# Forward pass of a multi-stage transformer with mLSTM, attention and retrieved experts

A Trainium2 kernel in raw Bass, and a series of changes to it. Each change is traced through the code, then its result is given.

The kernel unrolls a list, `STAGES`, and each engine runs its own part of every stage; `enter` waits on `stage_done`, which four drains raise per stage. Weight tiles stream through the three slots of `W`, loaded by the sync queue and released by PE through `tile_used`, while results land in PSUM banks that ACT and DVE empty. Most semaphore counts within a stage are a base taken from `running` plus an offset, given by `at(st, name, n)`. In `gather`, Pool fetches expert rows into `UROWS` and `VROWS`, DVE forms dot products and `WEIGHTS`, ACT scales `ident` into `DIAG`, and PE accumulates `DIAG` times `VROWS`. The semaphores `dots_ready`, `gelu_ready`, `weights_ready`, `diag_ready` and `mix_free` tie that chain together over eight ring slots.

## The inputs

The reference program's inputs, by name, type and shape:

~~~text
x: float32 [1, 256, 1024]
c: float32 [1, 1024]
ada_w: float32 [2, 1024, 6144]
ada_b: float32 [2, 6144]
norm_mix_g: float32 [2, 1024]
norm_ffn_g: float32 [2, 1024]
ma_w_in: float32 [1, 1024, 3088]
ma_conv_w: float32 [1, 4, 1024]
ma_b_if: float32 [1, 16]
ma_hnorm_g: float32 [1, 8, 128]
ma_w_out: float32 [1, 1024, 1024]
kv_ada_w: float32 [1024, 2048]
kv_ada_b: float32 [2048]
kv_norm_g: float32 [1024]
kv_w: float32 [1024, 2048]
k_norm_g: float32 [64]
sb_w_q: float32 [1, 1024, 1024]
sb_q_norm_g: float32 [1, 64]
sb_w_out: float32 [1, 1024, 1024]
peer_w_q: float32 [2, 1024, 2048]
peer_sub_keys: float32 [2, 2, 128, 128]
peer_u: float32 [2, 16384, 1024]
peer_v: float32 [2, 16384, 1024]
p_2: float32 [2, 1, 256, 256]
positions_2: int32 [1, 256]
g_ffn1_2: float32 [2, 1024]
g_mix_2: float32 [2, 1024]
g_ffn2_2: float32 [2, 1024]
g_ple_2: float32 [2, 1024]
ffn1_w_in_2: float32 [2, 1024, 5632]
ffn1_w_out_2: float32 [2, 2816, 1024]
ffn2_w_in_2: float32 [2, 1024, 5632]
ffn2_w_out_2: float32 [2, 2816, 1024]
ple_w_proj_2: float32 [2, 256, 1024]
ple_w_gate_2: float32 [2, 1024, 1024]
mla_w_in_2: float32 [1, 1024, 800]
mla_g_q_lat_2: float32 [1, 512]
mla_w_uq_2: float32 [1, 512, 1536]
mla_g_kv_lat_2: float32 [1, 256]
mla_w_ukv_2: float32 [1, 256, 2048]
mla_g_qn_2: float32 [1, 96]
mla_g_kn_2: float32 [1, 96]
mla_w_o_2: float32 [1, 1024, 1024]
fox_w_in_2: float32 [1, 1024, 3088]
fox_b_f_2: float32 [1, 16]
fox_g_qn_2: float32 [1, 64]
fox_g_kn_2: float32 [1, 64]
fox_w_o_2: float32 [1, 1024, 1024]
~~~

## The kernel

This version passes the check below. Parts that the changes do not touch are left out, as marked.

~~~python
import math
from contextlib import ExitStack
import numpy as np
import concourse.bass as bass
from concourse import mybir
F32 = mybir.dt.float32
I32 = mybir.dt.int32
U32 = mybir.dt.uint32
ALU = mybir.AluOpType
ACT = mybir.ActivationFunctionType
AX = mybir.AxisListType
P = 128
S = 256
NT = S // P
D = 1024
KD = D // P
TW = 512
EPS = 1e-6
HUGE = 3.0e38
MH, MQK, MV = 8, 64, 128
SH, SD = 16, 64
PH, PK, PTOP = 8, 128, 16
PSLOTS = PH * PTOP
FF = 2816
FB = FF // P
AH = 16
MLA_Q, MLA_KV, NOPE, ROPE, AV = 512, 256, 64, 32, 64
MLA_D = NOPE + ROPE
FOX_D = 64
HG = 4
RING = 3
SLOT = KD * TW
BATCH = 8
def build(nc, d):
    ctx = ExitStack()
    with ctx:
        def sb(name, shape, dt=F32):
            return ctx.enter_context(nc.sbuf_tensor("sb_" + name, shape, dt))
        def sem(name):
            return ctx.enter_context(nc.semaphore(name))
        X = sb("x", [P, NT, D])
        H = sb("h", [P, NT, D])
        XT = sb("xT", [P, KD, S])
        MOD = sb("mod", [P, 6 * D])
        KVMOD = sb("kvmod", [P, 2 * D])
        GAIN = sb("gain", [P, 2, D])
        W = sb("w", [P, RING, SLOT])
        CB = sb("cb", [P, KD, P])
# ... lines 49 to 67 left out
        ARENA = 20480
        A = sb("arena", [P, ARENA])
        PS = ctx.enter_context(nc.psum_tensor("ps", [P, 8, TW], F32))
        def part(start, *shape):
            n = int(np.prod(shape))
            assert start + n <= ARENA, (start, shape)
            v = A[:, start:start + n]
            if len(shape) == 2:
                v = v.rearrange("p (a b) -> p a b", b=shape[1])
            elif len(shape) == 3:
                v = v.rearrange("p (a b c) -> p a b c", b=shape[1], c=shape[2])
            elif len(shape) == 4:
                v = v.rearrange("p (a b c e) -> p a b c e", b=shape[1], c=shape[2], e=shape[3])
            return v
        def wslot(pos, kc, width):
            return W[:, pos % RING, 0:kc * width].rearrange("p (k n) -> p k n", n=width)
        STAGES = []
        def stage(kind, **kw):
            kw["kind"] = kind
            kw["n"] = len(STAGES)
            STAGES.append(kw)
        gains = []
        def norm(src, width, gain, shift=None, scale=None, dst=None):
            gains.append((gain, width))
            stage("norm", src=src, width=width, gain=len(gains) - 1, shift=shift, scale=scale,
                  dst=dst or (lambda t: H[:, t, 0:width]))
        def turn(jobs):
            stage("turn", jobs=jobs)
        def linear(name, kc, tiles, width, out):
            stage("linear", weights=name, kc=kc, tiles=tiles, width=width, out=out)
        def headnorm(src, heads, hd, gain, factor=1.0, times=None):
            gains.append((gain, heads * hd if times else hd))
            stage("headnorm", src=src, heads=heads, hd=hd, gain=len(gains) - 1, factor=factor, times=times)
        def model_norm(gain, shift=None, scale=None):
            norm(lambda t: X[:, t, :], D, gain, shift, scale)
        def mod(i):
            return MOD[:, i * D:(i + 1) * D]
        def copy_to(dst, width=TW):
            return lambda t, j: ("copy", dst[:, t, j * width:(j + 1) * width])
        def residual(gate):
            return lambda t, j: ("residual", X[:, t, j * TW:(j + 1) * TW],
                                 None if gate is None else gate[:, j * TW:(j + 1) * TW])
# ... lines 110 to 116 left out
        def ffn(name, gain):
            model_norm(gain)
            stage("ffn", weights=name)
        stage("ada", weights="ada_w0", bias="ada_b0", tiles=12, dst=MOD, scales=(1, 4))
        model_norm("norm_mix_g0", mod(0), mod(1))
        m_qk, m_conv = part(0, 8, S), part(2048, 8, S)
        m_v = part(4096, NT, MH, MV + 1)
        m_o = part(6160, NT, D)
        m_h = part(8208, NT, D)
        stage("linearT", weights="ma_w_qk", tiles=2, dst=m_qk)
        stage("linear", weights="ma_w_vo", kc=KD, tiles=4, width=TW,
              out=lambda t, j: ("copy by ACT", m_v[:, t, 4 * j:4 * j + 4, 0:MV]) if j < 2
              else ("sigmoid", m_o[:, t, (j - 2) * TW:(j - 1) * TW]))
        stage("gates", weights="ma_w_g", groups=2, m=MH)
        stage("conv")
        stage("mlstm")
        headnorm(m_h, MH, MV, "ma_hnorm_g", times=m_o)
        turn([(lambda t, k: m_h[:, t, k * P:(k + 1) * P], KD, P, XT)])
        linear("ma_w_out", KD, 2, TW, residual(mod(2)))
        peer(0)
        stage("ada", weights="ada_w1", bias="ada_b1", tiles=12, dst=MOD, scales=(1, 4))
# ... lines 138 to 153 left out
        def embed(i):
            model_norm(f"g_ple{i}")
            e_g, e_p = part(0, NT, D), part(2048, NT, 256)
            linear(f"ple_gate{i}", KD, 2, TW, lambda t, j: ("sigmoid", e_g[:, t, j * TW:(j + 1) * TW]))
            stage("fetch", name=f"p{i}", dst=e_p)
            turn([(lambda t, k: e_p[:, t, k * P:(k + 1) * P], 2, P, XT)])
            linear(f"ple_proj{i}", 2, 2, TW,
                   lambda t, j: ("residual", X[:, t, j * TW:(j + 1) * TW], e_g[:, t, j * TW:(j + 1) * TW]))
# ... lines 162 to 187 left out
        f_z = part(0, NT, 3 * D)
        f_qT, f_kT = part(6144, AH, S), part(10240, AH, S)
        linear("fox_w_in", KD, 6, TW, copy_to(f_z))
        stage("gates", weights="fox_w_g", groups=1, m=AH)
        headnorm(f_z[:, :, 0:D], AH, FOX_D, "fox_g_qn", factor=FOX_D ** -0.5)
        headnorm(f_z[:, :, D:2 * D], AH, FOX_D, "fox_g_kn")
        turn([(lambda t, h: f_z[:, t, h * FOX_D:(h + 1) * FOX_D], AH, FOX_D, f_qT),
              (lambda t, h: f_z[:, t, D + h * FOX_D:D + (h + 1) * FOX_D], AH, FOX_D, f_kT)])
        stage("softmax", qT=f_qT, kT=f_kT, dk=FOX_D, decay=True, work=14336,
              v=lambda s, h: f_z[:, s, 2 * D + h * FOX_D:2 * D + (h + 1) * FOX_D])
        turn([(lambda t, k: H[:, t, k * P:(k + 1) * P], KD, P, XT)])
        linear("fox_w_o", KD, 2, TW, residual(None))
        ffn("ffn2_1", "g_ffn2_1")
        embed(1)
        stage_done = sem("stage_done")
        consts_ready = sem("consts_ready")
        inputs_loaded = sem("inputs_loaded")
        gain_loaded = [sem("gain_loaded0"), sem("gain_loaded1")]
        bias_loaded = sem("bias_loaded")
        fetched = sem("fetched")
        stored = sem("stored")
        w_loaded = [sem(f"w_loaded{q}") for q in range(RING)]
        tile_used = sem("tile_used")
        names = ["bank_ready", "bank_free0", "bank_free1", "rms_ready", "h_ready", "sq_ready", "sum_ready",
# ... lines 212 to 220 left out
        SEM = {n: sem(n) for n in names}
        u_loaded = [sem(f"u_loaded{q}") for q in range(BATCH)]
        v_loaded = [sem(f"v_loaded{q}") for q in range(BATCH)]
        BANK_PAIRS = 3
        def counts(st):
# ... lines 226 to 258 left out
            elif k == "stick":
                n = SH // HG
                c = dict(scores_ready=n, soft_ready=n, log_in=n, between_ready=n, exponent_ready=n, exp_ready=n,
                         probs_ready=n, pv_ready=n, pv_taken=n)
            elif k == "softmax":
                n = AH // HG
                c = dict(scores_ready=n, max_ready=n, exp_ready=n, probsT_ready=3 * n, probsT_taken0=2 * n,
                         probsT_taken1=n, pv_ready=n, pv_taken=n)
            elif k == "ffn":
                c = dict(gu_ready=FB, hidden_silu=FB, hidden_ready=FB, mixed=1)
            elif k == "rope":
                c = dict(angles_ready=1, sines_ready=1)
            return c
        base = []
        running = {n: 0 for n in names}
        running.update(sines_ready=1, angles_ready=1)
        tiles_before = 0
        gathers_before = 0
        norms_before = 0
        ada_before = fetch_before = 0
        for st in STAGES:
            base.append(dict(running))
            for n_, v_ in counts(st).items():
                running[n_] += v_
            st["tile0"] = tiles_before
            tiles_before += {"ada": st.get("tiles", 0), "linear": st.get("tiles", 0),
                             "linearT": st.get("tiles", 0), "gates": 1, "subkeys": 1,
                             "ffn": FB}.get(st["kind"], 0)
            st["gather0"] = gathers_before
            gathers_before += st["kind"] == "gather"
            st["ada0"] = ada_before
            ada_before += st["kind"] == "ada"
            st["fetch0"] = fetch_before
            fetch_before += st["kind"] == "fetch"
        def at(st, name, n=0):
            return base[st["n"]][name] + n
        def enter(eng, st):
            if st["n"]:
                eng.wait_ge(stage_done, 4 * st["n"])
        def leave(eng):
            eng.drain().then_inc(stage_done, 1)
        def w_wait(eng, pos, lap=0):
            eng.wait_ge(w_loaded[pos % RING], (lap + pos // RING + 1) * 16)
        QUERY = part(0, 16, S)
        SCORE = part(4096, NT, 16, PK)
        CAND = part(8192, NT, PH, PTOP * PTOP)
        TOPV = part(12288, NT, PH, 2, PTOP)
        TOPI = part(12800, NT, PH, 2, PTOP).bitcast(U32)
        TOPIF = part(13312, NT, PH, 2, PTOP)
        BESTV = part(13824, NT, PH, PTOP)
        BESTI = part(14080, NT, PH * PTOP).bitcast(U32)
        BROW = part(14336, NT, PH * PTOP).bitcast(U32)
        BCOL = part(14592, NT, PH * PTOP).bitcast(U32)
        BROWF = part(14848, NT, PH * PTOP)
        BCOLF = part(15104, NT, PH * PTOP)
        HOT = part(0, PH, PTOP, PTOP)
        EXPROW = part(15360, NT, PH * PTOP)
        EXPCOL = part(15616, NT, PH * PTOP)
        PSUMS = part(15872, NT * PH)
        GATE = part(20224, NT, PSLOTS)
        EXPERT = part(19968, NT, PSLOTS).bitcast(I32)
        UROWS = part(0, BATCH, D)
        VROWS = part(8192, BATCH, D)
        DIAG = part(16384, BATCH, P)
        PEER_SMALL = part(18432, 256)
        DOTS = PEER_SMALL[:, 0:16].rearrange("p (a b) -> p a b", a=2)
        GELU = PEER_SMALL[:, 16:32].rearrange("p (a b) -> p a b", a=2)
        WEIGHTS = PEER_SMALL[:, 32:48].rearrange("p (a b) -> p a b", a=2)
        STAGED = part(18720, 2, PTOP).bitcast(I32)
        R0 = 10256
        g_i = A[0:16, R0:R0 + S]
        g_f = A[0:16, R0 + S:R0 + 2 * S]
        g_t = A[0:16, R0 + 2 * S:R0 + 3 * S]
        g_e = A[0:16, R0 + 3 * S:R0 + 4 * S]
        g_b = A[0:16, R0 + 4 * S:R0 + 5 * S]
        g_r = A[0:16, R0 + 5 * S:R0 + 6 * S]
        g_m = A[0:16, R0 + 6 * S:R0 + 7 * S]
        g_floor = A[0:16, R0 + 7 * S:R0 + 8 * S]
        m_rT = part(R0 + 8 * S, NT, MH)
        m_floor = part(R0 + 8 * S + 16, NT, MH)
        m_den = part(R0 + 8 * S + 32, 8)
        m_w = part(R0 + 8 * S + 64, 2, 3 * P)
# ... lines 341 to 351 left out
        def soft_bufs(st):
            w = st["work"]
            return A[:, w:w + 3 * TW], A[:, w + 3 * TW:w + 6 * TW]
        def soft_small(st):
            return small[:, 0:2 * HG], small[:, 16:16 + 2 * HG], small[:, 32:32 + 2 * HG]
        def head_square(st):
            n = st["heads"] * st["hd"]
            return H[:, :, :] if n <= D else part(11840, NT, n)
        def heads_of(src, t, n):
            return src[:, t, 0:n]
        f_gate = part(0, RING, S)
# ... lines 363 to 381 left out
        def _(sp):
            sp.dma_start(X[:, :, :], d["x"]).then_inc(inputs_loaded, 16)
            def load(st, name, j, pos, lap, floats):
                sp.wait_ge(tile_used, lap * RING + pos + 1)
                src = d[name][j] if isinstance(j, int) else \
                    d[name][bass.ds(j, 1)].rearrange("a p n -> (a p) n")
                sp.dma_start(W[:, pos % RING, 0:floats], src).then_inc(w_loaded[pos % RING], 16)
            for st in STAGES:
                k, pos = st["kind"], st["tile0"]
# ... lines 391 to 403 left out
                elif k == "ffn":
# ... lines 405 to 408 left out
                    for j in range(laps * RING, FB):
                        load(st, st["weights"], j, pos + j, 0, 3 * D)
            sp.wait_ge(stage_done, 4 * len(STAGES))
            sp.dma_start(d["out"], X[:, :, :]).then_inc(stored, 16)
            sp.wait_ge(stored, 16)
# ... lines 414 to 435 left out
            def gather(st):
                u_dram, v_dram = d[f"peer_u{st['layer']}"], d[f"peer_v{st['layer']}"]
                n0 = st["gather0"] * NT * PSLOTS
                def claim(name, count):
                    pool.wait_ge(SEM[name], count)
                    pool.sem_inc(SEM["claimed"], 1)
                def fetch(t, i, e):
                    m = n0 + t * PSLOTS + i * PTOP
                    pool.tensor_copy(STAGED[:, e, :], EXPERT[:, t, bass.ds(i * PTOP, PTOP)]
                                     ).then_inc(SEM["indices_staged"], 1)
                    claim("indices_staged", at(st, "indices_staged", t * PH + 1) + i)
                    for ab in range(2):
                        for ring, table, free, loaded in ((UROWS, u_dram, "expert_free", u_loaded),
                                                          (VROWS, v_dram, "mix_free", v_loaded)):
                            for q in range(BATCH):
                                claim(free, m + ab * BATCH + q + 1)
                                pool.indirect_dma_start(
                                    ring[:, q, :], None, table,
                                    bass.IndirectOffsetOnAxis(ap=STAGED[:, e, ab * BATCH + q:ab * BATCH + q + 1],
                                                              axis=0)).then_inc(loaded[q], 16)
                for t in range(NT):
                    with pool.Fori(0, PH // 2) as i:
                        for e in range(2):
                            fetch(t, i * 2 + e, e)
# ... lines 460 to 464 left out
        def used(pos, lap=0):
            return RING + pos + 1 + lap * RING
        @block.tensor
        def _(pe):
            mm, tr = nc.tensor.matmul, nc.tensor.transpose
            pe.wait_ge(consts_ready, 1)
            pe.drain().then_inc(tile_used, RING)
            def tile_product(st, lhs, kc, width, q, lap, free):
                pos = st["tile0"] + q
                w_wait(pe, pos, lap)
                w = wslot(pos, kc, width)
                for t in range(NT):
                    if free:
                        pe.wait_ge(SEM[f"bank_free{t}"], at(st, f"bank_free{t}", q - RING + 1) + lap * RING)
                    for k in range(kc):
                        ins = mm(PS[:, 2 * (q % RING) + t, 0:width], lhs(k, t), w[:, k, :],
                                 start=k == 0, stop=k == kc - 1)
                    ins.then_inc(SEM["bank_ready"] if t == 0 else tile_used, 1)
            def linear(st):
                kc, width, tiles = st["kc"], st["width"], st["tiles"]
                for j in range(tiles):
                    tile_product(st, lambda k, t: XT[:, k, t * P:(t + 1) * P], kc, width, j, 0, j >= RING)
            def ada(st):
                if st["n"] == 0:
                    pe.wait_ge(SEM["angles_ready"], 0 + 1)
                def one(q, lap, free):
                    pos = st["tile0"] + q
# ... lines 492 to 508 left out
            def linearT(st):
                for j in range(st["tiles"]):
# ... lines 511 to 513 left out
                    for b in range(4):
# ... lines 515 to 517 left out
                        for k in range(KD):
                            ins = mm(PS[:, n % 8, 0:S], w[:, k, b * P:(b + 1) * P], XT[:, k, :],
                                     start=k == 0, stop=k == KD - 1)
                        ins.then_inc(SEM["bank_ready"] if b < 3 else tile_used, 1)
            def gates(st):
                w_wait(pe, st["tile0"])
# ... lines 524 to 576 left out
            def subkeys(st):
                w_wait(pe, st["tile0"])
                w = wslot(st["tile0"], 2, PK)
                for t in range(NT):
                    for b in range(16):
                        ins = mm(PS[:, t * 4 + b // 4, (b % 4) * P:(b % 4 + 1) * P],
                                 QUERY[:, b, t * P:(t + 1) * P], w[:, b % 2, :], start=True, stop=True)
                        if b % 4 == 3:
                            ins.then_inc(tile_used if t * 4 + b // 4 == 7 else SEM["bank_ready"], 1)
            def gather(st):
                for b in range(4):
                    mm(PS[:, b, :], zrow[:, 0:P], zrow[:, :], start=True, stop=False, skip_group_check=True)
                m0 = st["gather0"] * NT * PSLOTS
                for t in range(NT):
                    with pe.Fori(0, PH) as i:
                        for ab in range(2):
                            for q in range(BATCH):
                                n = t * PSLOTS + ab * BATCH + q
                                pe.wait_ge(v_loaded[q], 16 * ((m0 + n) // BATCH + 1) + 32 * i)
                                pe.wait_ge(SEM["diag_ready"], at(st, "diag_ready", n + 1) + PTOP * i)
                                for c in range(2):
                                    ins = mm(PS[:, 2 * t + c, :], DIAG[:, q, :], VROWS[:, q, c * TW:(c + 1) * TW],
                                             start=False, stop=False, skip_group_check=True)
                                ins.then_inc(SEM["mix_free"], 1)
                for b in range(4):
                    ins = mm(PS[:, b, :], zrow[:, 0:P], zrow[:, :], start=False, stop=True, skip_group_check=True)
                ins.then_inc(SEM["mixed"], 1)
            def stick(st):
                qT, kT, v = st["qT"], st["kT"], st["v"]
                for g in range(SH // HG):
                    for h in range(HG):
                        hh = g * HG + h
# ... lines 609 to 664 left out
            def ffn(st):
                pos = st["tile0"]
                for b in range(4):
                    mm(PS[:, 4 + b, :], zrow[:, 0:P], zrow[:, :], start=True, stop=False, skip_group_check=True)
                def gate_up(q, lap):
                    w_wait(pe, pos + q, lap)
                    w = W[:, (pos + q) % RING, 0:2 * D].rearrange("p (a k n) -> p a k n", a=2, n=P)
                    for a in range(2):
                        for k in range(KD):
                            ins = mm(PS[:, q % RING, a * S:(a + 1) * S], w[:, a, k, :], XT[:, k, :],
                                     start=k == 0, stop=k == KD - 1)
                    ins.then_inc(SEM["gu_ready"], 1)
                def down(q, lap):
                    pe.wait_ge(SEM["hidden_ready"], at(st, "hidden_ready", q + 1) + lap * RING)
                    w = W[:, (pos + q) % RING, 2 * D:3 * D]
                    for t in range(NT):
                        for c in range(2):
                            ins = mm(PS[:, 4 + 2 * t + c, :], f_hidden[:, q % RING, t * P:(t + 1) * P],
                                     w[:, c * TW:(c + 1) * TW], start=False, stop=False, skip_group_check=True)
                    ins.then_inc(tile_used, 1)
                gate_up(0, 0)
                laps = (FB - 1) // RING
                with pe.Fori(0, laps) as i:
                    for q in range(RING):
                        gate_up(q + 1, i)
                        down(q, i)
                for q in range(laps * RING, FB - 1):
                    gate_up(q + 1, 0)
                    down(q, 0)
                down(FB - 1, 0)
                for b in range(4):
                    ins = mm(PS[:, 4 + b, :], zrow[:, 0:P], zrow[:, :], start=False, stop=True, skip_group_check=True)
                ins.then_inc(SEM["mixed"], 1)
# ... lines 698 to 706 left out
        def _(act):
            f = nc.scalar.activation
            def load_gain(n):
                name, width = gains[n]
                act.dma_start(GAIN[:, n % 2, 0:width], d[name].partition_broadcast(P)).then_inc(gain_loaded[n % 2], 16)
            act.dma_start(ccol[:, :], d["c"]).then_inc(bias_loaded, 16)
            act.dma_start(bias8[0:MH, :], d["ma_b_if"]).then_inc(inputs_loaded, 16)
            act.dma_start(bias16[:, :], d["fox_b_f"]).then_inc(inputs_loaded, 16)
            act.dma_start(m_cw, d["conv_w"]).then_inc(inputs_loaded, 16)
            act.dma_start(posi[:, :], d["positions"]).then_inc(inputs_loaded, 16)
            act.dma_start(r_freq, d["rope_freq"].partition_broadcast(P)).then_inc(rope_loaded, 16)
            load_gain(0)
            act.wait_ge(bias_loaded, 16)
            f(ccol[:, :], ccol[:, :], ACT.Silu).then_inc(SEM["sines_ready"], 1)
            def linear(st):
                for j in range(st["tiles"]):
                    for t in range(NT):
                        what, dst, *_ = st["out"](t, j)
                        if what in ("sigmoid", "copy by ACT") or (what == "copy" and t == 0):
                            if t == 0:
                                act.wait_ge(SEM["bank_ready"], at(st, "bank_ready", j + 1))
                            else:
                                act.wait_ge(tile_used, used(st["tile0"] + j))
                            src = PS[:, 2 * (j % RING) + t, 0:st["width"]]
                            if len(dst.shape) == 3:
                                src = src.rearrange("p (a b) -> p a b", b=dst.shape[2])
                            f(dst, src, ACT.Sigmoid if what == "sigmoid" else ACT.Copy
                              ).then_inc(SEM[f"bank_free{t}"], 1)
            def linearT(st):
                for n in range(0, 4 * st["tiles"], 2):
                    act.wait_ge(SEM["bank_ready"], at(st, "bank_ready", 3 * (n // 4) + n % 4 + 1))
                    f(st["dst"][:, n, :], PS[:, n % 8, 0:S], ACT.Copy).then_inc(SEM["turned_taken0"], 1)
            def log_sigmoid_in(m, pre, a, e):
                f(a[0:m, :], pre[0:m, :], ACT.Abs)
                act.drain()
                f(e[0:m, :], a[0:m, :], ACT.Exp, scale=-1.0)
                act.drain()
                f(e[0:m, :], e[0:m, :], ACT.Ln, bias=1.0).then_inc(SEM["log_out"], 1)
            def gates(st):
                act.wait_ge(inputs_loaded, 16 * 5)
                act.wait_ge(tile_used, used(st["tile0"]))
                if st["groups"] == 2:
                    f(g_i[0:MH, :], PS[0:MH, 0, 0:S], ACT.Identity, bias=bias8[0:MH, 0:1])
                    f(g_f[0:MH, :], PS[0:MH, 1, 0:S], ACT.Identity, bias=bias8[0:MH, 1:2])
                    act.drain().then_inc(SEM["gates_in"], 1)
                    log_sigmoid_in(MH, g_f, g_t, g_e)
                    act.wait_ge(SEM["rowsT_ready"], at(st, "rowsT_ready", 1))
                    f(m_floor, PS[:, 3, 0:NT * MH].rearrange("p (a b) -> p a b", b=MH), ACT.Exp
                      ).then_inc(SEM["floor_ready"], 1)
                else:
                    f(fx, PS[0:AH, 0, 0:S], ACT.Identity, bias=bias16[:, 0:1])
                    act.drain().then_inc(SEM["gates_in"], 1)
                    log_sigmoid_in(AH, fx, f_l, f_e)
            def taken(st, jobs):
                n = 0
                for _, chunks, width, dst in jobs:
                    for t in range(NT):
                        for c0 in range(0, chunks, 4):
                            if n % 2 == 0:
                                c1 = min(c0 + 4, chunks)
                                act.wait_ge(SEM["turned"], at(st, "turned", n + 1))
                                f(dst[0:width, c0:c1, t * P:(t + 1) * P],
                                  PS[0:width, n % 8, 0:(c1 - c0) * P].rearrange("p (a b) -> p a b", b=P),
                                  ACT.Copy).then_inc(SEM["turned_taken0"], 1)
                            n += 1
            def norm(st):
# ... lines 773 to 799 left out
            def mlstm(st):
                for h in range(MH):
                    act.wait_ge(SEM["exponent_ready"], at(st, "exponent_ready", h + 1))
                    f(m_w[:, h % 2, :], m_w[:, h % 2, :], ACT.Exp).then_inc(SEM["exp_ready"], 1)
            def subkeys(st):
                for t in range(NT):
                    for b in range(0, 4, 2):
                        n = t * 4 + b
                        act.wait_ge(SEM["bank_ready"], at(st, "bank_ready", n + 1))
                        f(SCORE[:, t, 4 * b:4 * b + 4, :], PS[:, n, :].rearrange("p (a b) -> p a b", b=P), ACT.Copy)
            def topk(st):
                act.wait_ge(SEM["top_shifted"], at(st, "top_shifted", 1))
                f(BESTV[:, :, :, :], BESTV[:, :, :, :], ACT.Exp).then_inc(SEM["top_exp"], 1)
            def gather(st):
                for t in range(NT):
                    with act.Fori(0, PH) as i:
                        for ab in range(2):
                            n = t * PSLOTS + ab * BATCH
                            act.wait_ge(SEM["dots_ready"], at(st, "dots_ready", n // BATCH + 1) + 2 * i)
                            f(GELU[:, ab, :], DOTS[:, ab, :], ACT.Gelu).then_inc(SEM["gelu_ready"], 1)
                            act.wait_ge(SEM["weights_ready"], at(st, "weights_ready", n // BATCH + 1) + 2 * i)
                            for q in range(BATCH):
                                act.wait_ge(SEM["mix_free"], at(st, "mix_free", n + q + 1) + PTOP * i)
                                f(DIAG[:, q, :], ident[:, :], ACT.Copy, scale=WEIGHTS[:, ab, q:q + 1]
                                  ).then_inc(SEM["diag_ready"], 1)
            def stick(st):
                for g in range(SH // HG):
                    act.wait_ge(SEM["scores_ready"], at(st, "scores_ready", g + 1))
                    z = PS[:, 0:3, :]
# ... lines 829 to 838 left out
            def softmax(st):
                prob, probT = soft_bufs(st)
                sums, nmax, rsum = soft_small(st)
                for g in range(AH // HG):
# ... lines 843 to 849 left out
                    for n in (0, 2):
                        act.wait_ge(SEM["probsT_ready"], at(st, "probsT_ready", 3 * g + n + 1))
                        f(probT[:, n * TW:(n + 1) * TW], PS[:, 3 + n, :], ACT.Copy).then_inc(SEM["probsT_taken0"], 1)
            def ffn(st):
                def one(q, lap):
                    act.wait_ge(SEM["gu_ready"], at(st, "gu_ready", q + 1) + lap * RING)
                    if not isinstance(lap, int) or q >= RING:
                        act.wait_ge(SEM["hidden_ready"], at(st, "hidden_ready", q - RING + 1) + lap * RING)
                    f(f_gate[:, q % RING, :], PS[:, q % RING, 0:S], ACT.Silu).then_inc(SEM["hidden_silu"], 1)
                hidden_loop(act, one)
            def rope(st):
                act.wait_ge(SEM["angles_ready"], at(st, "angles_ready", 1))
                f(r_cs, r_ang, ACT.Sin).then_inc(SEM["sines_ready"], 1)
            def ada(st):
                act.dma_start(st["dst"][:, 0:st["tiles"] * TW], d[st["bias"]].partition_broadcast(P)
                              ).then_inc(bias_loaded, 16)
            def fetch(st):
                act.dma_start(st["dst"], d[st["name"]]).then_inc(fetched, 16)
                act.wait_ge(fetched, 16 * (st["fetch0"] + 1))
# ... lines 869 to 877 left out
        def _(dve):
            v = nc.vector
            tt, ts, stt, cp = v.tensor_tensor, v.tensor_scalar, v.scalar_tensor_tensor, v.tensor_copy
            dve.drain().then_inc(SEM["expert_free"], BATCH)
            dve.drain().then_inc(SEM["mix_free"], BATCH)
            dve.wait_ge(consts_ready, 1)
            dve.wait_ge(SEM["sines_ready"], 1)
            for k in range(KD):
                ts(CB[:, k, :], ones[:, :], ccol[:, k:k + 1], None, ALU.mult)
            dve.drain().then_inc(SEM["angles_ready"], 1)
            def ada(st):
                pos, tiles, dst = st["tile0"], st["tiles"], st["dst"]
                dve.wait_ge(bias_loaded, 16 * (st["ada0"] + 2))
                def one(q, lap):
                    dve.wait_ge(tile_used, used(pos + q, lap))
                    o = dst[:, q * TW:(q + 1) * TW] if isinstance(lap, int) else \
                        dst[:, bass.ds(lap * (RING * TW) + q * TW, TW)]
                    tt(o, o, PS[:, 2 * (q % RING), :], ALU.add).then_inc(SEM["bank_free0"], 1)
                if tiles % RING == 0 and tiles >= 2 * RING:
                    with dve.Fori(0, tiles // RING) as i:
# ... lines 898 to 905 left out
            def linear(st):
                for j in range(st["tiles"]):
                    for t in range(NT):
                        what, dst, *gate = st["out"](t, j)
                        if what == "residual" or (what == "copy" and t == 1):
                            if t == 0:
                                dve.wait_ge(SEM["bank_ready"], at(st, "bank_ready", j + 1))
                            else:
                                dve.wait_ge(tile_used, used(st["tile0"] + j))
                            src = PS[:, 2 * (j % RING) + t, 0:st["width"]]
                            if what == "copy":
                                if len(dst.shape) == 3:
                                    src = src.rearrange("p (a b) -> p a b", b=dst.shape[2])
                                cp(dst, src).then_inc(SEM[f"bank_free{t}"], 1)
                            elif gate[0] is None:
                                tt(dst, dst, src, ALU.add).then_inc(SEM[f"bank_free{t}"], 1)
                            else:
                                tmp = H[:, t, j * TW:(j + 1) * TW]
                                tt(tmp, gate[0], src, ALU.mult).then_inc(SEM[f"bank_free{t}"], 1)
                                dve.drain()
                                tt(dst, dst, tmp, ALU.add)
            def linearT(st):
                for n in range(1, 4 * st["tiles"], 2):
# ... lines 929 to 932 left out
                    cp(st["dst"][:, n, :], PS[:, n % 8, 0:S]).then_inc(SEM["turned_taken1"], 1)
            def log_sigmoid_cumsum(st, m, pre, e, t_, out):
                dve.wait_ge(SEM["gates_in"], at(st, "gates_in", 1))
                dve.wait_ge(SEM["log_out"], at(st, "log_out", 1))
# ... lines 937 to 941 left out
            def gates(st):
                if st["groups"] == 2:
# ... lines 944 to 951 left out
                    dve.wait_ge(SEM["rowsT_ready"], at(st, "rowsT_ready", 1))
                    cp(m_rT, PS[:, 2, 0:NT * MH].rearrange("p (a b) -> p a b", b=MH)).then_inc(SEM["rows_taken"], 1)
                else:
                    log_sigmoid_cumsum(st, AH, fx, f_e, f_l, f_c)
                    ts(f_c[0:AH, :], f_c[0:AH, :], -1.0, None, ALU.mult)
            def taken(st, jobs):
                n = 0
                for _, chunks, width, dst in jobs:
                    for t in range(NT):
                        for c0 in range(0, chunks, 4):
                            if n % 2 == 1:
                                c1 = min(c0 + 4, chunks)
                                dve.wait_ge(SEM["turned"], at(st, "turned", n + 1))
                                cp(dst[0:width, c0:c1, t * P:(t + 1) * P],
                                   PS[0:width, n % 8, 0:(c1 - c0) * P].rearrange("p (a b) -> p a b", b=P)
                                   ).then_inc(SEM["turned_taken1"], 1)
                            n += 1
            def gain_wait(st):
                n = st["gain"]
                dve.wait_ge(gain_loaded[n % 2], 16 * (n // 2 + 1))
# ... lines 972 to 1028 left out
            def mlstm(st):
                def exponent(h):
# ... lines 1031 to 1037 left out
                    dve.drain()
                    ts(m_w[:, b, :], m_w[:, b, :], 0.0, None, ALU.min).then_inc(SEM["exponent_ready"], 1)
                exponent(0)
                for h in range(MH):
# ... lines 1042 to 1067 left out
            def subkeys(st):
                for t in range(NT):
                    for b in range(1, 4, 2):
# ... lines 1071 to 1075 left out
                        cp(SCORE[:, t, 4 * b:4 * b + 4, :], PS[:, n, :].rearrange("p (a b) -> p a b", b=P))
            def best16(rows, vals, idx):
                for r, x, i in zip(rows, vals, idx):
                    v.max(x[:, 0:8], r)
# ... lines 1080 to 1092 left out
            def topk(st):
# ... lines 1094 to 1117 left out
                for t in range(NT):
                    for place, half, out in ((BROWF, 0, EXPROW), (BCOLF, 1, EXPCOL)):
# ... lines 1120 to 1124 left out
                        v.tensor_reduce(out=out[:, t, :].rearrange("p (h k) -> p h k", k=PTOP), in_=HOT,
                                        axis=AX.X, op=ALU.add)
                        dve.drain()
                stt(EXPERT, EXPROW, float(PK), EXPCOL, ALU.mult, ALU.add)
                dve.wait_ge(SEM["top_exp"], at(st, "top_exp", 1))
                v.tensor_reduce(out=PSUMS.rearrange("p (a b) -> p a b", b=PH), in_=BESTV, axis=AX.X, op=ALU.add)
                dve.drain()
                v.reciprocal(PSUMS, PSUMS)
                dve.drain()
                tt(GATE.rearrange("p t (h k) -> p t h k", k=PTOP), BESTV,
                   PSUMS.rearrange("p (a b) -> p a b", b=PH).unsqueeze(3).to_broadcast(shape), ALU.mult)
            def gather(st):
                m0 = st["gather0"] * NT * PSLOTS
                for t in range(NT):
                    with dve.Fori(0, PH) as i:
                        for ab in range(2):
                            n = t * PSLOTS + ab * BATCH
                            for q in range(BATCH):
                                dve.wait_ge(u_loaded[q], 16 * ((m0 + n) // BATCH + 1) + 32 * i)
                                v.tensor_tensor_reduce(out=UROWS[:, q, :], in0=UROWS[:, q, :], in1=H[:, t, :], scale=1.0,
                                                       scalar=0.0, op0=ALU.mult, op1=ALU.add,
                                                       accum_out=DOTS[:, ab, q:q + 1]
                                                       ).then_inc(SEM["expert_free"], 1)
                            dve.drain().then_inc(SEM["dots_ready"], 1)
                            dve.wait_ge(SEM["gelu_ready"], at(st, "gelu_ready", n // BATCH + 1) + 2 * i)
                            if st["gather0"] or n >= 2 * BATCH:
                                dve.wait_ge(SEM["diag_ready"], at(st, "diag_ready", t * PSLOTS) + PTOP * i)
                            else:
                                dve.wait_ge(SEM["diag_ready"], PTOP * i)
                            tt(WEIGHTS[:, ab, :], GELU[:, ab, :], GATE[:, t, bass.ds(i * PTOP + ab * BATCH, BATCH)],
                               ALU.mult).then_inc(SEM["weights_ready"], 1)
                dve.wait_ge(SEM["mixed"], at(st, "mixed", 1))
            def mix_in(st):
                for t in range(NT):
                    tt(H[:, t, :], PS[:, 2 * t:2 * t + 2, :].rearrange("p a b -> p (a b)"), mod(5), ALU.mult)
                dve.drain()
                for t in range(NT):
                    tt(X[:, t, :], X[:, t, :], H[:, t, :], ALU.add)
            def stick(st):
                view = lambda b: b.rearrange("p (a b) -> p a b", b=TW)
# ... lines 1165 to 1169 left out
                for g in range(SH // HG):
# ... lines 1171 to 1179 left out
                    dve.drain()
                    ts(k_exp, k_exp, 0.0, None, ALU.min).then_inc(SEM["exponent_ready"], 1)
                    dve.wait_ge(SEM["exp_ready"], at(st, "exp_ready", g + 1))
                    masked(k_att)
# ... lines 1184 to 1186 left out
                       ).then_inc(SEM["pv_taken"], 1)
            def softmax(st):
                prob, probT = soft_bufs(st)
                sums, nmax, rsum = soft_small(st)
                for g in range(AH // HG):
                    dve.wait_ge(SEM["scores_ready"], at(st, "scores_ready", g + 1))
                    early = prob[:, 0:TW].rearrange("p (h n) -> p h n", n=P)
                    late = prob[:, TW:3 * TW].rearrange("p (h n) -> p h n", n=S)
                    tt(early, PS[:, 0, :].rearrange("p (h n) -> p h n", n=P),
                       causal[:, P:S].unsqueeze(1).to_broadcast([P, HG, P]), ALU.add)
                    tt(late, PS[:, 1:3, :].rearrange("p a (h n) -> p (a h) n", n=S),
                       causal[:, :].unsqueeze(1).to_broadcast([P, HG, S]), ALU.add)
                    dve.drain()
                    v.tensor_reduce(out=nmax[:, 0:HG], in_=early, axis=AX.X, op=ALU.max, negate=True)
                    v.tensor_reduce(out=nmax[:, HG:2 * HG], in_=late, axis=AX.X, op=ALU.max, negate=True)
                    dve.drain().then_inc(SEM["max_ready"], 1)
                    dve.wait_ge(SEM["probsT_ready"], at(st, "probsT_ready", 3 * g + 2))
                    cp(probT[:, TW:2 * TW], PS[:, 4, :]).then_inc(SEM["probsT_taken1"], 1)
                    dve.wait_ge(SEM["exp_ready"], at(st, "exp_ready", g + 1))
# ... lines 1206 to 1219 left out
            def rope(st):
# ... lines 1221 to 1243 left out
                for above, sign in ((ALU.is_gt, -1.0), (ALU.is_lt, 1.0)):
# ... lines 1245 to 1247 left out
                    dve.drain()
                ts(r_ang, r_ang, 3.1415925, -3.1415925, ALU.min, ALU.max).then_inc(SEM["angles_ready"], 1)
                dve.wait_ge(SEM["sines_ready"], at(st, "sines_ready", 1))
                cs = r_cs.rearrange("p (c t n) -> p c t n", c=2, n=half)
                tmp = r_tmp.rearrange("p (c h n) -> p c h n", c=4, n=half)
# ... lines 1253 to 1263 left out
            def ffn(st):
                def one(q, lap):
                    dve.wait_ge(SEM["hidden_silu"], at(st, "hidden_silu", q + 1) + lap * RING)
                    if not isinstance(lap, int) or q >= RING:
                        dve.wait_ge(tile_used, used(st["tile0"] + q - RING, lap))
                    tt(f_hidden[:, q % RING, :], f_gate[:, q % RING, :], PS[:, q % RING, S:2 * S], ALU.mult
                       ).then_inc(SEM["hidden_ready"], 1)
                hidden_loop(dve, one)
                dve.wait_ge(SEM["mixed"], at(st, "mixed", 1))
                for t in range(NT):
                    stt(X[:, t, :], PS[:, 4 + 2 * t:6 + 2 * t, :].rearrange("p a b -> p (a b)"), 0.5, X[:, t, :],
                        ALU.mult, ALU.add)
# ... lines 1276 to 1284 left out
def kernel(**inputs):
# ... lines 1286 to 1288 left out
    def tiles(w, width):
        k, n = w.shape
        w = w.reshape(k // P, P, n // width, width).transpose(2, 1, 0, 3)
        return np.ascontiguousarray(w.reshape(n // width, P, (k // P) * width))
# ... lines 1293 to 1296 left out
    def tokens(x):
        return np.ascontiguousarray(x.reshape(NT, P, -1).transpose(1, 0, 2))
    def columns(x):
        return np.ascontiguousarray(x.reshape(-1, P).T)
# ... lines 1301 to 1354 left out
    for name, x in t.items():
        x = np.ascontiguousarray(x)
        arrays["in_" + name] = x
        d[name] = nc.dram_tensor("in_" + name, x.shape, mybir.dt.from_np(x.dtype), kind="ExternalInput").ap()
    d["out"] = nc.dram_tensor("out_0", (P, NT, D), F32, kind="ExternalOutput").ap()
# ... lines 1360 to 1364 left out
~~~

## The check

Each version is built for the chip and then run in the instruction-level simulator with its race detector on. The run must end, and the outputs must be finite and agree with the reference within bounds. A version can fail by a data race (a PSUM bank conflict among them), a semaphore race, a deadlock, NaN or inf, wrong values, a read of memory that it has not written, or a refusal by the build. The simulator fills memory that was never written with NaN and refuses most reads of bytes that still belong to an earlier tile.

## Change 1, to the kernel above

This one passes the check and is taken as given; some later changes start from it.

~~~diff
--- before.py
+++ after.py
@@ -1147,10 +1147,7 @@
                                                        ).then_inc(SEM["expert_free"], 1)
                             dve.drain().then_inc(SEM["dots_ready"], 1)
                             dve.wait_ge(SEM["gelu_ready"], at(st, "gelu_ready", n // BATCH + 1) + 2 * i)
-                            if st["gather0"] or n >= 2 * BATCH:
-                                dve.wait_ge(SEM["diag_ready"], at(st, "diag_ready", t * PSLOTS) + PTOP * i)
-                            else:
-                                dve.wait_ge(SEM["diag_ready"], PTOP * i)
+                            dve.wait_ge(SEM["diag_ready"], at(st, "diag_ready", t * PSLOTS) + PTOP * i)
                             tt(WEIGHTS[:, ab, :], GELU[:, ab, :], GATE[:, t, bass.ds(i * PTOP + ab * BATCH, BATCH)],
                                ALU.mult).then_inc(SEM["weights_ready"], 1)
                 dve.wait_ge(SEM["mixed"], at(st, "mixed", 1))
~~~

## Change 2, to the kernel above

~~~diff
--- before.py
+++ after.py
@@ -31,6 +31,9 @@
 RING = 3
 SLOT = KD * TW
 BATCH = 8
+GATHER_HEADS = PH
+def tile_floats(kc, width):
+    return kc * width
 def build(nc, d):
     ctx = ExitStack()
     with ctx:
@@ -125,7 +128,7 @@
         m_h = part(8208, NT, D)
         stage("linearT", weights="ma_w_qk", tiles=2, dst=m_qk)
         stage("linear", weights="ma_w_vo", kc=KD, tiles=4, width=TW,
-              out=lambda t, j: ("copy by ACT", m_v[:, t, 4 * j:4 * j + 4, 0:MV]) if j < 2
+              out=lambda t, j: ("copy", m_v[:, t, 4 * j:4 * j + 4, 0:MV]) if j < 2
               else ("sigmoid", m_o[:, t, (j - 2) * TW:(j - 1) * TW]))
         stage("gates", weights="ma_w_g", groups=2, m=MH)
         stage("conv")
@@ -199,6 +202,10 @@
         linear("fox_w_o", KD, 2, TW, residual(None))
         ffn("ffn2_1", "g_ffn2_1")
         embed(1)
+        if d.get("list"):
+            print([(s_["n"], s_["kind"]) for s_ in STAGES])
+        if d.get("stop") is not None:
+            del STAGES[d["stop"]:]
         stage_done = sem("stage_done")
         consts_ready = sem("consts_ready")
         inputs_loaded = sem("inputs_loaded")
@@ -320,6 +327,7 @@
         UROWS = part(0, BATCH, D)
         VROWS = part(8192, BATCH, D)
         DIAG = part(16384, BATCH, P)
+        JUNK = part(17408, D)
         PEER_SMALL = part(18432, 256)
         DOTS = PEER_SMALL[:, 0:16].rearrange("p (a b) -> p a b", a=2)
         GELU = PEER_SMALL[:, 16:32].rearrange("p (a b) -> p a b", a=2)
@@ -588,7 +596,7 @@
                     mm(PS[:, b, :], zrow[:, 0:P], zrow[:, :], start=True, stop=False, skip_group_check=True)
                 m0 = st["gather0"] * NT * PSLOTS
                 for t in range(NT):
-                    with pe.Fori(0, PH) as i:
+                    with pe.Fori(0, GATHER_HEADS) as i:
                         for ab in range(2):
                             for q in range(BATCH):
                                 n = t * PSLOTS + ab * BATCH + q
@@ -718,6 +726,8 @@
             load_gain(0)
             act.wait_ge(bias_loaded, 16)
             f(ccol[:, :], ccol[:, :], ACT.Silu).then_inc(SEM["sines_ready"], 1)
+            def take(st, idx, dst, src, fn=ACT.Copy):
+                pass
             def linear(st):
                 for j in range(st["tiles"]):
                     for t in range(NT):
@@ -736,7 +746,7 @@
                 for n in range(0, 4 * st["tiles"], 2):
                     act.wait_ge(SEM["bank_ready"], at(st, "bank_ready", 3 * (n // 4) + n % 4 + 1))
                     f(st["dst"][:, n, :], PS[:, n % 8, 0:S], ACT.Copy).then_inc(SEM["turned_taken0"], 1)
-            def log_sigmoid_in(m, pre, a, e):
+            def log_sigmoid_in(st, rows, m, pre, a, e):
                 f(a[0:m, :], pre[0:m, :], ACT.Abs)
                 act.drain()
                 f(e[0:m, :], a[0:m, :], ACT.Exp, scale=-1.0)
@@ -749,14 +759,14 @@
                     f(g_i[0:MH, :], PS[0:MH, 0, 0:S], ACT.Identity, bias=bias8[0:MH, 0:1])
                     f(g_f[0:MH, :], PS[0:MH, 1, 0:S], ACT.Identity, bias=bias8[0:MH, 1:2])
                     act.drain().then_inc(SEM["gates_in"], 1)
-                    log_sigmoid_in(MH, g_f, g_t, g_e)
+                    log_sigmoid_in(st, None, MH, g_f, g_t, g_e)
                     act.wait_ge(SEM["rowsT_ready"], at(st, "rowsT_ready", 1))
                     f(m_floor, PS[:, 3, 0:NT * MH].rearrange("p (a b) -> p a b", b=MH), ACT.Exp
                       ).then_inc(SEM["floor_ready"], 1)
                 else:
                     f(fx, PS[0:AH, 0, 0:S], ACT.Identity, bias=bias16[:, 0:1])
                     act.drain().then_inc(SEM["gates_in"], 1)
-                    log_sigmoid_in(AH, fx, f_l, f_e)
+                    log_sigmoid_in(st, None, AH, fx, f_l, f_e)
             def taken(st, jobs):
                 n = 0
                 for _, chunks, width, dst in jobs:
@@ -812,7 +822,7 @@
                 f(BESTV[:, :, :, :], BESTV[:, :, :, :], ACT.Exp).then_inc(SEM["top_exp"], 1)
             def gather(st):
                 for t in range(NT):
-                    with act.Fori(0, PH) as i:
+                    with act.Fori(0, GATHER_HEADS) as i:
                         for ab in range(2):
                             n = t * PSLOTS + ab * BATCH
                             act.wait_ge(SEM["dots_ready"], at(st, "dots_ready", n // BATCH + 1) + 2 * i)
@@ -1136,7 +1146,7 @@
             def gather(st):
                 m0 = st["gather0"] * NT * PSLOTS
                 for t in range(NT):
-                    with dve.Fori(0, PH) as i:
+                    with dve.Fori(0, GATHER_HEADS) as i:
                         for ab in range(2):
                             n = t * PSLOTS + ab * BATCH
                             for q in range(BATCH):
@@ -1193,7 +1203,9 @@
                     early = prob[:, 0:TW].rearrange("p (h n) -> p h n", n=P)
                     late = prob[:, TW:3 * TW].rearrange("p (h n) -> p h n", n=S)
                     tt(early, PS[:, 0, :].rearrange("p (h n) -> p h n", n=P),
-                       causal[:, P:S].unsqueeze(1).to_broadcast([P, HG, P]), ALU.add)
+                       causal[:, P:S].unsqueeze(1).to_broadcast([P, HG, P]), ALU.add) if False else \
+                        tt(early, PS[:, 0, :].rearrange("p (h n) -> p h n", n=P),
+                           causal[:, P:S].unsqueeze(1).to_broadcast([P, HG, P]), ALU.add)
                     tt(late, PS[:, 1:3, :].rearrange("p a (h n) -> p (a h) n", n=S),
                        causal[:, :].unsqueeze(1).to_broadcast([P, HG, S]), ALU.add)
                     dve.drain()
~~~

The change turns the `m_v` output into a plain `"copy"`, names the gather loop bound `GATHER_HEADS`, and adds debugging hooks, unused helpers and equivalent rewrites. Two things are to be checked: whether the ACT and DVE halves of the `m_v` copy wait for their banks and raise `bank_free0` and `bank_free1` as counted, and whether the `GATHER_HEADS` loops match Pool's `PH // 2` loop of paired fetches.

In `linear`, ACT takes a `"copy"` only at `t == 0`, DVE takes it at `t == 1`, and a `"sigmoid"` goes to ACT for both. Both copy halves wait for PE, on `bank_ready` and `tile_used`. Over four tiles `bank_free0` gets four raises, all from ACT. `bank_free1` also gets four, but DVE gives those of tiles 0 and 1 and ACT those of tiles 2 and 3.

PE's tile 3 reuses bank 1 and first waits for `q - RING + 1` = 1 raise of `bank_free1` above the base, meant as DVE's copy of tile 0. PE fills tiles 0 to 2 without any bank wait. Up to its sigmoid of tile 2 at `t == 1`, ACT waits in this stage on PE's `bank_ready` and `tile_used` alone, not on DVE. Its raise can therefore satisfy PE while DVE has yet to read bank 1, and PE overwrites that bank.

`GATHER_HEADS` is `PH` = 8, and Pool runs `PH // 2` = 4 trips of two fetches, also 8, so the gather loops agree. The deciding fault is the two raisers of `bank_free1`.

Verdict: it fails with a semaphore race.

Result: the version failed with a semaphore race.

~~~text
SemaphoreRace: Activation (I-5652) increments semaphore 114:bank_free1 from 2 to 3 and is not ordered after PE (I-2506)'s wait for it >= 1, which can be met by DVE (I-6931) (incremented it to 1) and also by this update: on hardware the wait may pass after either.
~~~

## Change 3, on top of change 1

~~~diff
--- before.py
+++ after.py
@@ -199,6 +199,10 @@
         linear("fox_w_o", KD, 2, TW, residual(None))
         ffn("ffn2_1", "g_ffn2_1")
         embed(1)
+        if d.get("list"):
+            print([(s_["n"], s_["kind"]) for s_ in STAGES])
+        if d.get("stop") is not None:
+            del STAGES[d["stop"]:]
         stage_done = sem("stage_done")
         consts_ready = sem("consts_ready")
         inputs_loaded = sem("inputs_loaded")
@@ -271,7 +275,7 @@
             return c
         base = []
         running = {n: 0 for n in names}
-        running.update(sines_ready=1, angles_ready=1)
+        running.update(sines_ready=1, angles_ready=1, diag_ready=1)
         tiles_before = 0
         gathers_before = 0
         norms_before = 0
@@ -718,6 +722,7 @@
             load_gain(0)
             act.wait_ge(bias_loaded, 16)
             f(ccol[:, :], ccol[:, :], ACT.Silu).then_inc(SEM["sines_ready"], 1)
+            act.drain().then_inc(SEM["diag_ready"], 1)
             def linear(st):
                 for j in range(st["tiles"]):
                     for t in range(NT):
~~~

The change has ACT raise `diag_ready` once at start-up, starts that semaphore's running base at 1, and adds optional listing and truncation of `STAGES`. Two things are to be checked: whether every wait on `diag_ready` in PE and DVE counts the extra increment, and whether `d.get("list")` and `d.get("stop")` leave `STAGES` whole in a normal build.

ACT's new `act.drain().then_inc(SEM["diag_ready"], 1)` stands before its stage code and executes once. `running` now begins with `diag_ready=1`; `base.append(dict(running))` copies that, and each stage only adds to it, so every base is one higher, as is the real count. PE's `at(st, "diag_ready", n + 1) + PTOP * i` therefore still needs the completed `DIAG` of its own slot: in each gather the first wait is base + 1 and the last base + 256, against 256 raises by ACT.

DVE's only form of the wait, in the version it starts from, is `at(st, "diag_ready", t * PSLOTS) + PTOP * i`. It takes the same base, so it asks for 128t + 16i completed slots of this gather, which include every earlier reader of the half being written.

`kernel` fills `d` with one DRAM tensor per named array and with `d["out"]`. `d.get` gives `None` for a key that a normal build does not supply, so neither body runs: nothing is printed and `del STAGES[d["stop"]:]` is not reached.

Verdict: it passes the check.

Result: the version passed the check.

## Change 4, on top of change 3

~~~diff
--- before.py
+++ after.py
@@ -1152,7 +1152,10 @@
                                                        ).then_inc(SEM["expert_free"], 1)
                             dve.drain().then_inc(SEM["dots_ready"], 1)
                             dve.wait_ge(SEM["gelu_ready"], at(st, "gelu_ready", n // BATCH + 1) + 2 * i)
-                            dve.wait_ge(SEM["diag_ready"], at(st, "diag_ready", t * PSLOTS) + PTOP * i)
+                            if st["gather0"] or n >= 2 * BATCH:
+                                dve.wait_ge(SEM["diag_ready"], at(st, "diag_ready", t * PSLOTS) + PTOP * i)
+                            else:
+                                dve.wait_ge(SEM["diag_ready"], PTOP * i)
                             tt(WEIGHTS[:, ab, :], GELU[:, ab, :], GATE[:, t, bass.ds(i * PTOP + ab * BATCH, BATCH)],
                                ALU.mult).then_inc(SEM["weights_ready"], 1)
                 dve.wait_ge(SEM["mixed"], at(st, "mixed", 1))
~~~

The change restores the two-way `diag_ready` wait in the DVE `gather`, with the bare `PTOP * i` used in the first gather's first token tile. Two things are to be checked: whether that bare threshold, given the start-up increment, with the `gelu_ready` wait orders the `WEIGHTS` write after ACT's earlier reads, and whether the other branch's `at` base counts that increment.

ACT has raised `diag_ready` once at start-up, so the bare `PTOP * i` is met with 16i - 1 slots done. For `ab` = 0 the earlier readers of `WEIGHTS[:, 0, :]` end at slot 16i - 9, inside that count. For `ab` = 1 they end at slot 16i - 1, which the bare wait omits.

The `gelu_ready` wait closes that gap. The Gelu for `ab` = 1 of head i follows, on ACT's strict FIFO queue, the wait before slot 16i + 7. That wait asks for `mix_free` at base + 16i + 8: eight seeds and 16i finished matmul pairs. The Trainium skill's page on TensorE says matmuls complete in program order, so slot 16i - 1 is among them. PE issued it only after `diag_ready` reached base + 16i, with base 1 here, so that slot's read of `WEIGHTS` had completed. At `i` = 0 the gather has no earlier reader.

The other branch uses `at`, whose base starts from `diag_ready=1`. In the first gather at `t` = 1 it asks for 1 + 128 + 16i, the start-up raise plus every slot of earlier heads.

Verdict: it passes the check.

Result: the version passed the check.

## Change 5, on top of change 1

~~~diff
--- before.py
+++ after.py
@@ -271,7 +271,7 @@
             return c
         base = []
         running = {n: 0 for n in names}
-        running.update(sines_ready=1, angles_ready=1)
+        running.update(sines_ready=1, angles_ready=1, diag_ready=1)
         tiles_before = 0
         gathers_before = 0
         norms_before = 0
@@ -718,6 +718,7 @@
             load_gain(0)
             act.wait_ge(bias_loaded, 16)
             f(ccol[:, :], ccol[:, :], ACT.Silu).then_inc(SEM["sines_ready"], 1)
+            act.drain().then_inc(SEM["diag_ready"], 1)
             def linear(st):
                 for j in range(st["tiles"]):
                     for t in range(NT):
~~~

The change adds a start-up drain on ACT that increments `diag_ready` and starts that semaphore's entry in `running` at 1. Two things are to be checked: whether PE's wait in `gather` for `DIAG[:, q, :]` is shifted by exactly the extra increment, and whether the DVE wait before `WEIGHTS` is written is shifted likewise for every `t` and `i`.

The drain raises `diag_ready` once, before any stage code on ACT, and depends only on ACT's own start-up instructions and the load that they wait for. `running` gives the semaphore 1 from the start, and `base.append(dict(running))` carries that into every stage. PE waits for `at(st, "diag_ready", n + 1) + PTOP * i`. In the first gather slot 0 needs one raise above the base and the last slot needs 128 + 15 + 1 + 112 = 256. ACT supplies exactly 256 in `gather`, one per write of a `DIAG[:, q, :]`. The extra raise sits in both base and count, so it cannot stand in for a missing `DIAG`.

DVE waits for `at(st, "diag_ready", t * PSLOTS) + PTOP * i` with the same base, for both halves of a head. Above the base this is 0 at `t` = 0, `i` = 0, then 16 at `i` = 1, 128 at `t` = 1, `i` = 0, and 240 at its last head. Each number equals the slots of all earlier heads, so every earlier ACT read of the half being written has completed. None of those slots needs the write being held, so no wait closes on itself.

Verdict: it passes the check.

Result: the version passed the check.
